# A change to a kernel

A Trainium2 kernel in Tile. Each change is traced through the code before it is run; then its result is given, and at the end why.

## The inputs

From the reference program:

~~~python
D_MODEL = 1024
BATCH = 1
SEQ = 256
DEPTH = 2
HEAD_DIM = 64
ROPE_THETA = 10000.0
EPS = 1e-6
Q_BLOCK = 128
A_HEADS = 4
MOBA_BLOCK = 256
MOBA_TOPK = 3
B_HEADS = 8
B_KV_HEADS = 2
WINDOW = 128
C_HEADS = 4
C_HALF = HEAD_DIM // 2
N_BRANCH = 3
D_FF = 2816
CONV_W = 3
A_W = A_HEADS * HEAD_DIM
B_QW = B_HEADS * HEAD_DIM
B_KVW = B_KV_HEADS * HEAD_DIM
C_W = C_HEADS * HEAD_DIM
IN_SIZES = (A_W, A_W, A_W, B_QW, B_KVW, B_KVW, C_W, C_W, C_W, N_BRANCH * D_MODEL)
IN_COLS = sum(IN_SIZES)
SPLIT_POINTS = tuple(np.cumsum(IN_SIZES)[:-1].tolist())
RWKV_HEADS = 8
RWKV_HEAD_DIM = 64
RWKV_WIDTH = RWKV_HEADS * RWKV_HEAD_DIM
DECAY_LORA = 64
AAA_LORA = 64
GATE_LORA = 128
RWKV_GN_EPS = 64e-5
RWKV_COLS = 3 * RWKV_WIDTH + DECAY_LORA + AAA_LORA + GATE_LORA
CONF_WIDTH = 256
CONF_CONV_WIDTH = 31
CONF_COLS = 2 * CONF_WIDTH
SHORT_WIDTH = 256
SHORT_CONV_WIDTH = 3
SHORT_COLS = 3 * SHORT_WIDTH
N_BRANCHES = 3
GATE_COLS = N_BRANCHES * D_MODEL
N_EXPERTS = 8
TOP_K = 2
def setup_inputs(seed=0):
    out = dict(first_inputs(seed))
    for name, value in second_inputs(seed + 1).items():
        if name != "x":
            out[name + "_2"] = value
    return out
def setup_inputs(seed=0):
    import zlib
    import numpy as np
    out = dict(_drawn_inputs(seed))
    spreads = {}
    factors = {'qn_a': 7.883,
     'kn_a': 8.0,
     'qn_b': 8.0,
     'kn_b': 8.0,
     'sinks': 7.046,
     'qn_c': 3.396,
     'kn_c': 3.256,
     'subln': 3.274,
     'conv_b': 4.725,
     'rwkv_w2_2': 8.0,
     'rwkv_a0_2': 5.546,
     'rwkv_k_k_2': 43.535,
     'rwkv_k_a_2': 7.489,
     'rwkv_ln_g_2': 30.483,
     'rwkv_ln_b_2': 29.517,
     'conf_dw_b_2': 5.206,
     'conf_ln_g_2': 21.696,
     'conf_ln_b_2': 23.408}
    for name, (base, spread) in spreads.items():
        noise = np.random.default_rng([zlib.crc32(name.encode()), seed]).standard_normal(out[name].shape)
        drawn = base * np.exp(spread * noise) if base else spread * noise
        out[name] = __import__('jax').numpy.asarray(drawn.astype(out[name].dtype))
    for name, factor in factors.items():
        out[name] = (out[name] * factor).astype(out[name].dtype)
    return out
~~~

## The kernel

This version passes the check below. Parts that the changes do not touch are left out, as marked.

~~~python
import math
from contextlib import ExitStack
import numpy as np
import concourse.bass as bass
import concourse.tile as tile
from concourse import mybir
from concourse._compat import with_exitstack
F32 = mybir.dt.float32
F32R = mybir.dt.float32r
I32 = mybir.dt.int32
AF = mybir.ActivationFunctionType
ALU = mybir.AluOpType
AX = mybir.AxisListType
PSUM = bass.MemoryType.PSUM
T = 256
D = 1024
FF = 2816
NEG = -1.0e30
RAW_BUFS = 3
TG_BUFS = 4
R2_BUFS = 39
S2_BUFS = 15
B4_BUFS = 7
M2_BUFS = 13
HL_BUFS = 3
ALPHA = (2.0 * 2) ** 0.25
DECAY_C = math.exp(-0.5)
BC1 = {}
_o = 0
for _n, _s in (("qn_a", 64), ("kn_a", 64), ("qn_b", 64), ("kn_b", 64), ("qn_c", 32), ("kn_c", 32),
               ("sinks", 8), ("lam_q1", 32), ("lam_k1", 32), ("lam_q2", 32), ("lam_k2", 32), ("subln", 64)):
    BC1[_n] = (_o, _o + _s)
    _o += _s
# ... lines 34 to 38 left out
for _n, _s in (("mu", 14), ("w0", 4), ("a0", 4), ("k_k", 4), ("k_a", 4), ("r_k", 4), ("ln_g", 4), ("ln_b", 4),
               ("dw", 62), ("dw_b", 2), ("cln_g", 2), ("cln_b", 2), ("sdw", 6)):
    COL2[_n] = (_o, _o + _s)
    _o += _s
COL2_N = _o
CST = {}
# ... lines 45 to 50 left out
CST_N = _o
def constants():
    c = np.zeros((128, CST_N), np.float32)
    def put(n, a):
        lo, hi = CST[n]
        c[:, lo:hi] = a
# ... lines 57 to 71 left out
    for b in (1, 2, 4, 8, 16, 32):
        rb, cb = s // b, t // b
        lev.append((rb % 2 == 1) & (cb == rb - 1))
    put("lev", np.concatenate(lev, 1))
    rb, cb = s, t
# ... lines 77 to 88 left out
    for dim in (64, 32):
# ... lines 90 to 92 left out
        cs, sn = np.cos(ang), np.sin(ang)
        rope.append(np.stack([np.concatenate([cs, cs], 1), np.concatenate([-sn, sn], 1)], 1))
    r = np.concatenate(rope, 2).reshape(2, 128, 2 * 96).transpose(1, 0, 2)
    return c, masks, bs.reshape(4, 256), np.ascontiguousarray(r, dtype=np.float32)
def units(w, kt, cols):
    k, n = w.shape[-2:]
    lead = w.shape[:-2]
    a = w.reshape(lead + (k // (128 * kt), kt, 128, n // cols, cols))
    nl = len(lead)
    a = a.transpose(tuple(range(nl)) + (nl + 3, nl, nl + 2, nl + 1, nl + 4))
    return np.ascontiguousarray(a).reshape(lead + (-1, 128, kt * cols))
def colvec(v):
    return np.ascontiguousarray(v.reshape(-1, 128).T)
QB_PERM = [0, 4, 1, 5, 2, 6, 3, 7]
def prep(inp):
# ... lines 108 to 117 left out
    wpb = a["w_pb"].reshape(2, 8, 64, D)[:, QB_PERM].reshape(2, 512, D)
    wp = units(np.concatenate([a["w_pa"], wpb, a["w_pc"]], 1), 8, 256)
    wo = units(a["w_out"], 2, 1024)
    wu = a["w_up"].reshape(2, D, 2, 22, 128).transpose(0, 1, 3, 2, 4).reshape(2, D, 2 * FF)
    wu = units(wu, 8, 256)
    wd = units(a["w_down"], 2, 1024)
    o["w1"] = np.concatenate(u + [g.reshape(2, 12, 128, 2048), wp, wo, wu, wd], 1)
    bc = [a[n][:, QB_PERM] if n == "sinks" else a[n] for n in BC1]
    o["bc1"] = np.concatenate(bc, 1)
# ... lines 127 to 134 left out
    g = units(wi[:, :, 3072:], 8, 256).reshape(2, 3, 4, 128, 2048).transpose(0, 2, 1, 3, 4)
    wp = units(np.concatenate([a["conf_w_o_2"], a["short_w_o_2"], a["rwkv_w_o_2"]], 1), 8, 256)
    wo = units(a["w_out_2"], 2, 1024)
    o["w2"] = np.concatenate([f, g.reshape(2, 12, 128, 2048), wp, wo], 1)
    gu = np.stack([a["ffn_w_gate_2"][0].reshape(D, 22, 128), a["ffn_w_up_2"][0].reshape(D, 22, 128)], 2)
    o["wf"] = np.concatenate([units(gu.reshape(D, 2 * FF), 8, 256), units(a["ffn_w_down_2"][0], 2, 1024)], 0)
    mg, mu_ = a["moe_w_gate_2"][0], a["moe_w_up_2"][0]
    blk = []
    for w in (mg, mu_):
        m = units(w[:, :, :2560], 4, 512).reshape(8, 5, 2, 128, 2048)
        t = units(w[:, :, 2560:], 8, 256)
        blk.append((m, t))
    main = np.stack([blk[0][0], blk[1][0]], 2).reshape(8, 20, 128, 2048)
    tail = np.concatenate([blk[0][1], blk[1][1]], 1)
# ... lines 149 to 155 left out
    for i in range(2):
        c = [colvec(a["rwkv_mu_2"][i])]
        for n in ("w0", "a0", "k_k", "k_a", "r_k", "ln_g", "ln_b"):
            c.append(colvec(a[f"rwkv_{n}_2"][i].reshape(-1)))
        c.append(a["conf_dw_2"][i].reshape(31, 2, 128).transpose(2, 1, 0).reshape(128, 62))
        for n in ("dw_b", "ln_g", "ln_b"):
            c.append(colvec(a[f"conf_{n}_2"][i]))
        c.append(a["short_dw_2"][i].reshape(3, 2, 128).transpose(2, 1, 0).reshape(128, 6))
        cols.append(np.concatenate(c, 1))
    o["col2"] = np.stack(cols)
    o["bc2"] = np.stack([a["ln1_g_2"], a["ln1_b_2"], a["ln2_g_2"], a["ln2_b_2"]], 1)
# ... lines 167 to 169 left out
class Kern:
    def __init__(self, ctx, tc, aps):
        self.tc, self.nc, self.a = tc, tc.nc, aps
        nc = self.nc
        E = ctx.enter_context
        self.cp = E(tc.tile_pool(name="cp", bufs=1))
        self.dp = E(tc.tile_pool(name="dp", bufs=1, space=bass.MemoryType.DRAM))
        self.nwp = 0
        self.mp = E(tc.tile_pool(name="mp", bufs=1))
        self.ps = E(tc.tile_pool(name="ps", bufs=1, space=PSUM))
        self.cst = self.cp.tile([128, CST_N], F32, name="cst")
        nc.gpsimd.dma_start(self.cst, aps["cst"])
        self.eps = {}
    def weights(self, ctx, raw, hl):
        self.wp = ctx.enter_context(self.tc.tile_pool(name="wp%d" % self.nwp, bufs=1))
        self.nwp += 1
        self.raw_bufs, self.hl_bufs = raw, hl
    def c(self, n):
        lo, hi = CST[n]
        return self.cst[:, lo:hi]
    def acc(self, shape, nm="acc"):
        return self.ps.tile(shape, F32, name="acc", bufs=4)
    def mmt(self, shape):
        return self.ps.tile(shape, F32, name="mm", bufs=2)
    def trt(self, shape):
        return self.ps.tile(shape, F32, name="tr", bufs=2)
    def unit(self, src, halves=(0, 1)):
        nc = self.nc
        raw = self.wp.tile([128, 2048], F32, name="wraw", bufs=self.raw_bufs)
        sl = slice(1024 * halves[0], 1024 * halves[-1] + 1024)
        nc.sync.dma_start(raw[:, sl], src[:, sl])
        hl = {}
        for n in halves:
            s = slice(1024 * n, 1024 * n + 1024)
            h = self.wp.tile([128, 1024], F32R, name="wh", bufs=self.hl_bufs)
            l = self.wp.tile([128, 1024], F32R, name="wl", bufs=self.hl_bufs)
            nc.scalar.activation(h, raw[:, s], AF.Copy)
            nc.vector.tensor_tensor(l, raw[:, s], h.bitcast(F32), op=ALU.subtract)
            hl[n] = (h, l)
        def get(c0, n):
            h, l = hl[c0 // 1024]
            c0 %= 1024
            return h[:, c0:c0 + n], l[:, c0:c0 + n]
        return get
    def mm3(self, out, st, mv, start, stop):
        nc = self.nc
        nc.tensor.matmul(out, st[0], mv[0], start=start, stop=False)
        nc.tensor.matmul(out, st[0], mv[1], start=False, stop=False)
        nc.tensor.matmul(out, st[1], mv[0], start=False, stop=stop)
    def split(self, h, l, src, scale=None):
        nc = self.nc
        if scale is None:
            nc.scalar.activation(h, src, AF.Copy)
            nc.vector.tensor_tensor(l, src, h.bitcast(F32), op=ALU.subtract)
        elif isinstance(scale, float):
            nc.scalar.activation(h, src, AF.Copy, scale=scale)
            nc.vector.scalar_tensor_tensor(l, src, scale, h.bitcast(F32), op0=ALU.mult, op1=ALU.subtract)
        else:
            nc.scalar.activation(h, src, AF.Identity, scale=scale)
            nc.vector.scalar_tensor_tensor(l, src, scale, h.bitcast(F32), op0=ALU.mult, op1=ALU.subtract)
    def rsq(self, ss, n, eps, name):
        nc = self.nc
        shp = list(ss.shape)
        big = shp[-1] > 16
        name, nb = ("big", 1) if big else (name, 2)
        v = self.mp.tile(shp, F32, name=name + "_v", bufs=nb)
        s = self.mp.tile(shp, F32, name=name + "_s", bufs=nb)
        r = self.mp.tile(shp, F32, name=name + "_r", bufs=nb)
        nc.vector.tensor_scalar(v, ss, 1.0 / n, eps, op0=ALU.mult, op1=ALU.add)
        nc.scalar.activation(s, v, AF.Sqrt)
        nc.vector.reciprocal(r, s)
        nc.vector.tensor_tensor(s, r, r, op=ALU.mult)
        nc.vector.tensor_tensor(s, s, v, op=ALU.mult)
        nc.vector.tensor_scalar(s, s, -0.5, 1.5, op0=ALU.mult, op1=ALU.add)
        nc.vector.tensor_tensor(r, r, s, op=ALU.mult)
        return r
    def transpose_x(self, src, gain=None):
        nc = self.nc
        h = self.mp.tile([128, 8, T], F32R, name="xTh", bufs=1)
        l = self.mp.tile([128, 8, T], F32R, name="xTl", bufs=1)
        for k2 in range(4):
            p = self.trt([128, 2, 2, 128])
            for k in range(2):
                for a in range(2):
                    nc.tensor.transpose(p[:, k, a, :], src[a, k2 // 2][:, (2 * (k2 % 2) + k) * 128:(2 * (k2 % 2) + k + 1) * 128],
                                        self.c("ident"))
            if gain is None:
                self.split(h[:, 2 * k2:2 * k2 + 2, :], l[:, 2 * k2:2 * k2 + 2, :], p.rearrange("p k a t -> p k (a t)"))
            else:
                for k in range(2):
                    kk = 2 * k2 + k
                    self.split(h[:, kk, :], l[:, kk, :], p[:, k].rearrange("p a t -> p (a t)"), gain[:, kk:kk + 1])
        return h, l
    def rms_T(self, x, gain):
        nc = self.nc
        s4 = self.mp.tile([128, 4], F32, name="ss4", bufs=2)
# ... lines 266 to 269 left out
        ss = self.mp.tile([128, 2], F32, name="ss", bufs=2)
# ... lines 271 to 278 left out
    def s2(self):
        return self.mp.tile([128, 512], F32, name="s2", bufs=S2_BUFS)
    def s2v(self):
        return self.s2().rearrange("p (a b) -> p a b", a=2)
    def load_x(self):
        self.x = {}
        for a in range(2):
            for h in range(2):
                self.x[a, h] = self.s2()
                self.nc.sync.dma_start(self.x[a, h], self.a["x"][a * 128:a * 128 + 128, h * 512:h * 512 + 512])
    def ws(self, out, u, xT, kts, col, cols=256, k0=0):
        for n, k in enumerate(kts):
            self.mm3(out, u(k * cols + col, 128), (xT[0][:, k0 + n], xT[1][:, k0 + n]),
                     n == 0, n == len(kts) - 1)
    def tgt(self):
        return self.gp.tile([128, 2, T], F32, name="tg", bufs=self.tg_bufs)
    def gate(self, src):
        u = self.unit(src)
        tg = self.tgt()
        p = self.mmt([128, 2, T])
        for m in range(2):
            self.ws(p[:, m], u, self.xT, range(8), m * 128)
        self.nc.scalar.activation(tg, p, AF.Tanh, scale=0.5)
        return tg
    def merge(self, m, u, yT, k0, kn, tg, acc=True):
        nc = self.nc
        p = self.trt([128, 2, T])
        for f in range(2):
            self.ws(p[:, f], u, yT, range(k0, k0 + kn), f * 128)
        nc.vector.scalar_tensor_tensor(tg, tg, 1.0, p, op0=ALU.add, op1=ALU.mult)
        if m is None:
            return tg
        nc.vector.tensor_tensor(m, m, tg, op=ALU.add)
        return m
    def w_out(self, srcs, ms):
        accs = [self.acc([128, 512]) for _ in range(4)]
        for j, s in enumerate(srcs):
            m = ms(j)
            mh, ml = self.hl_pair()
            self.split(mh, ml, m, 0.5)
            self.xs_unit(accs, self.unit(s), (mh, ml), j == 0, j == len(srcs) - 1)
        return accs
    def xs_unit(self, accs, u, xT, first, last):
        for k in range(2):
            for a in range(2):
                for hf in range(2):
                    ts = slice(a * 128, a * 128 + 128)
                    self.mm3(accs[2 * a + hf], (xT[0][:, k, ts], xT[1][:, k, ts]), u(k * 1024 + hf * 512, 512),
                             first and k == 0, last and k == 1)
    def norm_rope(self, ps, a, nh, d, ct, st, dst):
# ... lines 329 to 332 left out
        ss = self.ap_.tile([128, 16], F32, name="hss", bufs=2)
# ... lines 334 to 340 left out
        hh = nh // g
        t2 = sq
        v4 = lambda z, lo, hi: z[:, :n].rearrange("p (g h d) -> p g h d", g=g, d=d)[:, :, :, lo:hi]
        bc = lambda z, lo, hi: z[:, :, None, lo:hi].to_broadcast([128, g, hh, hi - lo])
        nc.vector.tensor_tensor(v4(dst, 0, d), v4(xn, 0, d), bc(ct, 0, d), op=ALU.mult)
        nc.vector.tensor_tensor(v4(t2, 0, d // 2), v4(xn, d // 2, d), bc(st, 0, d // 2), op=ALU.mult)
        nc.vector.tensor_tensor(v4(t2, d // 2, d), v4(xn, 0, d // 2), bc(st, d // 2, d), op=ALU.mult)
        nc.vector.tensor_tensor(dst[:, :n], dst[:, :n], t2[:, :n], op=ALU.add)
    def rope_tabs(self, bc):
        nc = self.nc
        rp = self.ap_.tile([128, 2, 2 * 96], F32, name="rope", bufs=1)
        nc.gpsimd.dma_start(rp, self.a["rope"])
        tabs = {}
        for nm, d, gl in (("a", 64, ("qn_a", "kn_a")), ("b", 64, ("qn_b",)), ("bk", 64, ("kn_b",)),
                          ("c", 32, ("qn_c", "kn_c"))):
            ct = self.ap_.tile([128, 2, len(gl), d], F32, name="ct" + nm, bufs=1)
            st = self.ap_.tile([128, 2, len(gl), d], F32, name="st" + nm, bufs=1)
            tab = rp.rearrange("p a (s e) -> p a s e", s=2)
            o = 0 if d == 64 else 64
            for gi, g in enumerate(gl):
# ... lines 361 to 369 left out
    def heads4(self, heads, masks, scale, sink=None):
        nc = self.nc
        mx = self.ap_.tile([128, 4, 2], F32, name="mx", bufs=2)
        nb = self.ap_.tile([128, 4, 2], F32, name="nb", bufs=2)
        den = self.ap_.tile([128, 4, 2], F32, name="den", bufs=2)
        r = self.ap_.tile([128, 4, 2], F32, name="rden", bufs=2)
        P = self.ap_.tile([128, 4, 384], F32, name="P", bufs=2)
        for h, (q, k) in enumerate(heads):
# ... lines 378 to 380 left out
            for t, sl in enumerate((slice(0, 128), slice(128, 384))):
                nc.vector.tensor_tensor_reduce(P[:, h, sl], s[:, sl], masks[:, sl], 1.0, NEG, op0=ALU.add, op1=ALU.max,
                                               accum_out=mx[:, h, t:t + 1])
        if sink is None:
            nc.vector.tensor_scalar(nb, mx, -scale, None, op0=ALU.mult)
        else:
            sk = sink[:, :, None].to_broadcast([128, 4, 2])
            nc.vector.scalar_tensor_tensor(nb, mx, scale, sk, op0=ALU.mult, op1=ALU.max)
            nc.vector.tensor_scalar(nb, nb, -1.0, None, op0=ALU.mult)
        for h in range(4):
            for t, sl in enumerate((slice(0, 128), slice(128, 384))):
                nc.scalar.activation(P[:, h, sl], P[:, h, sl], AF.Exp, scale=scale, bias=nb[:, h, t:t + 1],
                                     accum_out=den[:, h, t:t + 1])
        if sink is not None:
            es = self.ap_.tile([128, 4, 2], F32, name="es", bufs=2)
# ... lines 396 to 400 left out
    def pT(self, p, eng):
        nc = self.nc
        t = self.trt([128, 3, 128])
        for b in range(3):
            nc.tensor.transpose(t[:, b, :], p[:, b * 128:(b + 1) * 128], self.c("ident"))
        o = self.ap_.tile([128, 3, 128], F32, name="pT", bufs=3)
        if eng:
            nc.scalar.activation(o, t, AF.Copy)
        else:
            nc.vector.tensor_copy(o, t)
        return o
    def attn_layer(self, i):
        nc, a_ = self.nc, self.a
        w = a_["w1"]
        ctx = ExitStack()
        with ctx:
            self.weights(ctx, 3, 4)
            self.ap_ = ctx.enter_context(self.tc.tile_pool(name="ap%d" % i, bufs=1))
            self.gp, self.tg_bufs = self.ap_, 12
            col = self.ap_.tile([128, COL1_N], F32, name="col1", bufs=1)
            nc.gpsimd.dma_start(col, a_["col1"][i])
            bc = self.ap_.tile([128, BC1_N], F32, name="bc1", bufs=1)
            nc.gpsimd.dma_start(bc, a_["bc1"][i:i + 1].to_broadcast([128, BC1_N]))
            B = lambda n: bc[:, BC1[n][0]:BC1[n][1]]
            tabs = self.rope_tabs(bc)
            masks = self.ap_.tile([128, 2, 384], F32, name="masks", bufs=1)
            nc.gpsimd.dma_start(masks, a_["masks"])
            lp = self.ap_.tile([128, 2, 32], F32, name="lp", bufs=1)
            l2 = self.ap_.tile([128, 2], F32, name="l2", bufs=1)
            nlam = self.ap_.tile([128, 1], F32, name="nlam", bufs=1)
# ... lines 431 to 437 left out
            sg = self.ap_.tile([128, 64], F32, name="sg", bufs=1)
# ... lines 439 to 441 left out
            V = self.ap_.tile([128, 2, 640], F32, name="V", bufs=1)
            QA = self.ap_.tile([128, 5, T], F32, name="Q", bufs=2)
            QB = self.ap_.tile([128, 5, T], F32, name="Q", bufs=2)
            QC = self.ap_.tile([128, 5, T], F32, name="Q", bufs=2)
            def to_T(src, nb, dst, b0, a):
                p = self.trt([128, nb, 128])
                for b in range(nb):
                    nc.tensor.transpose(p[:, b], src[:, b * 128:(b + 1) * 128], self.c("ident"))
                nc.scalar.activation(dst[:, b0:b0 + nb, a * 128:(a + 1) * 128], p, AF.Copy)
            for g in range(4):
                us = [self.unit(w[i, 2 * g + kh]) for kh in range(2)]
# ... lines 453 to 478 left out
            yh = self.ap_.tile([128, 8, T], F32R, name="yTh", bufs=1)
            yl = self.ap_.tile([128, 8, T], F32R, name="yTl", bufs=1)
            self.yT = (yh, yl)
            def hd(Q, qb, kb, base, n):
                return Q[base:base + n, qb, :], Q[base:base + n, kb, :]
            def plain(heads, mk, scale, sink, vcols, kt0):
                P, r = self.heads4(heads, masks[:, mk], scale, sink)
                for t, sl in enumerate((slice(0, 128), slice(128, 384))):
                    nc.vector.tensor_tensor(P[:, :, sl], P[:, :, sl],
# ... lines 488 to 505 left out
            for hp in range(2):
                P, r = self.heads4([hd(QC, hp, 2 + hp, 32 * c, 32) for c in range(4)], masks[:, 0],
                                   32 ** -0.5, None)
                rl = self.ap_.tile([128, 4, 2], F32, name="rl", bufs=2)
# ... lines 510 to 525 left out
            ss = self.ap_.tile([128, 8], F32, name="ycs", bufs=1)
# ... lines 527 to 536 left out
            self.split(yh[:, 6:8], yl[:, 6:8], p.rearrange("p b a t -> p b (a t)"))
            tg = [[self.gate(w[i, 9 + 3 * j + b]) for b in range(3)] for j in range(4)]
            def merged(j):
                u = self.unit(w[i, 21 + j])
                m = None
                for b, (k0, kn) in enumerate(((0, 2), (2, 4), (6, 2))):
                    m = self.merge(m, u, tuple(z[:, k0:k0 + kn] for z in self.yT), k0, kn, tg[j][b])
                return m
            self.hl_pair = lambda: [self.ap_.tile([128, 2, T], F32R, name=n, bufs=1) for n in ("mh", "ml")]
            accs = self.w_out([w[i, 25 + j] for j in range(4)], merged)
            for a in range(2):
                for hf in range(2):
                    nc.vector.tensor_tensor(self.x[a, hf], self.x[a, hf], accs[2 * a + hf], op=ALU.add)
    def mlp_layer(self, i):
        nc, a_ = self.nc, self.a
        w = a_["w1"]
        ctx = ExitStack()
        self.weights(ctx, 4, 7)
        fp = ctx.enter_context(self.tc.tile_pool(name="fp%d" % i, bufs=1))
        col = fp.tile([128, COL1_N], F32, name="col1", bufs=1)
        nc.gpsimd.dma_start(col, a_["col1"][i])
        cw = col[:, COL1["conv_w"][0]:COL1["conv_w"][1]]
        cb = col[:, COL1["conv_b"][0]:COL1["conv_b"][1]]
        with ctx:
            xT = self.rms_T(self.x, col[:, COL1["mlp_norm"][0]:COL1["mlp_norm"][1]])
            accs = [self.acc([128, 512]) for _ in range(4)]
            for j in range(22):
# ... lines 564 to 568 left out
                for m in range(2):
                    f = 2 * j + m
                    nc.scalar.activation(y[:, m], p[:, m], AF.Identity, scale=cw[:, 88 + f:89 + f], bias=cb[:, f:f + 1])
                    for s in (1, 2):
                        nc.vector.scalar_tensor_tensor(y[:, m, s:], p[:, m, :T - s],
                                                       cw[:, (2 - s) * 44 + f:(2 - s) * 44 + f + 1], y[:, m, s:],
                                                       op0=ALU.mult, op1=ALU.add)
                if j % 2 == 0:
                    gt = (fp.tile([128, 2, T], F32R, name="gh", bufs=2), fp.tile([128, 2, T], F32R, name="gl", bufs=2))
# ... lines 578 to 584 left out
    def glu(self, fp, g, v, gh, gl):
        nc = self.nc
        n = g.shape[-1]
        th = fp.tile([128, n], F32, name="th", bufs=2)
        nc.scalar.activation(th, g, AF.Tanh, scale=0.5)
        nc.vector.scalar_tensor_tensor(th, th, 1.0, g, op0=ALU.add, op1=ALU.mult)
        nc.vector.scalar_tensor_tensor(th, th, 0.5, v, op0=ALU.mult, op1=ALU.mult)
        self.split(gh, gl, th)
    def fm_pair(self, u, xT):
        p = self.mmt([128, 2, T])
        for m in range(2):
            self.ws(p[:, m], u, xT, range(8), m * 128)
        return p
    def conv_fm(self, dst, src, taps, n, bias=None):
        nc = self.nc
        if bias is None:
            nc.scalar.activation(dst, src, AF.Identity, scale=taps[:, n - 1:n])
        else:
            nc.scalar.activation(dst, src, AF.Identity, scale=taps[:, n - 1:n], bias=bias)
        for s in range(1, n):
            nc.vector.scalar_tensor_tensor(dst[:, s:], src[:, :T - s], taps[:, n - 1 - s:n - s], dst[:, s:],
                                           op0=ALU.mult, op1=ALU.add)
    def hybrid_layer(self, i):
        nc, a_ = self.nc, self.a
        w = a_["w2"]
        ctx = ExitStack()
        with ctx:
            self.weights(ctx, 2, 3)
            rp = self.rp = ctx.enter_context(self.tc.tile_pool(name="rp%d" % i, bufs=1))
            self.gp, self.tg_bufs = rp, 14
            col = rp.tile([128, COL2_N], F32, name="col2", bufs=1)
            nc.gpsimd.dma_start(col, a_["col2"][i])
            C = lambda n: col[:, COL2[n][0]:COL2[n][1]]
            lora = rp.tile([128, 2, 512], F32, name="lora", bufs=1)
            nc.gpsimd.dma_start(lora, a_["lora"][i].rearrange("p (s n) -> p s n", s=2))
            bsel = rp.tile([4, 2, 128], F32, name="bsel", bufs=1)
            nc.gpsimd.dma_start(bsel, a_["bsel"].rearrange("p (f m) -> p f m", f=2))
            hc = rp.tile([128, 14 + 8 + 8 + 62 + 4], F32, name="hc", bufs=1)
            om, hw0, ha0 = hc[:, 0:14], hc[:, 14:18], hc[:, 18:22]
            hka, oka, dwh = hc[:, 22:26], hc[:, 26:30], hc[:, 30:92]
            hlg, hlb = hc[:, 92:94], hc[:, 94:96]
            V = nc.vector
# ... lines 627 to 630 left out
            V.tensor_scalar(oka, C("k_a"), -0.5, 1.0, op0=ALU.mult, op1=ALU.add)
            V.tensor_scalar(dwh, C("dw"), 0.5, None, op0=ALU.mult)
            V.tensor_scalar(hlg, C("cln_g"), 0.5, None, op0=ALU.mult)
            V.tensor_scalar(hlb, C("cln_b"), 0.5, None, op0=ALU.mult)
            rst = rp.tile([128, 512], F32, name="rst", bufs=1)
# ... lines 636 to 638 left out
            spill = self.dp.tile([128, 4, 512], F32, name="spill", bufs=1)
# ... lines 640 to 642 left out
            ytiles = lambda: (rp.tile([128, 4, T], F32R, name="yTh", bufs=1), rp.tile([128, 4, T], F32R, name="yTl", bufs=1))
            yT2 = yh, yl = ytiles()
            def shifted(p, f0, dst):
                for m in range(2):
                    f = f0 + m
                    nc.scalar.activation(dst[:, m], p[:, m], AF.Identity, scale=om[:, f:f + 1])
                    V.scalar_tensor_tensor(dst[:, m, 1:], p[:, m, :T - 1], C("mu")[:, f:f + 1], dst[:, m, 1:],
                                           op0=ALU.mult, op1=ALU.add)
            pq = self.s2v()
            shifted(self.fm_pair(self.unit(w[i, 0]), xT), 12, pq)
            nc.scalar.activation(pq[0:64, 0], pq[0:64, 0], AF.Tanh)
            nc.scalar.activation(pq[:, 1], pq[:, 1], AF.Tanh, scale=0.5)
            V.tensor_scalar(pq[:, 1], pq[:, 1], 1.0, 0.5, op0=ALU.add, op1=ALU.mult)
            finals = []
            for g in range(2):
                tl = []
                for n, f0 in ((1, 4), (2, 0), (3, 8)):
                    t = rp.tile([128, 2, T], F32, name="krv"[n - 1] + "t", bufs=1)
                    shifted(self.fm_pair(self.unit(w[i, 3 * g + n]), xT), f0 + 2 * g, t)
                    tl.append(t)
                finals.append(self.rwkv_group(g, ytiles, tl[1], tl[0], tl[2], pq, lora, bsel, rst, C, hw0, ha0, hka, oka))
            th = self.tgt()
            p = self.fm_pair(self.unit(w[i, 7]), xT)
            nc.scalar.activation(th, p, AF.Tanh, scale=0.5)
            p = self.fm_pair(self.unit(w[i, 8]), xT)
            u = self.tgt()
            V.scalar_tensor_tensor(u, th, 1.0, p, op0=ALU.add, op1=ALU.mult)
            cv = self.tgt()
            for m in range(2):
                self.conv_fm(cv[:, m], u[:, m], dwh[:, 31 * m:31 * m + 31], 31, C("dw_b")[:, m:m + 1])
            gc = self.tgt()
            nc.scalar.activation(gc, self.fm_pair(self.unit(w[i, 9]), xT), AF.Copy)
            p = self.fm_pair(self.unit(w[i, 10]), xT)
            q = self.tgt()
            V.tensor_tensor(q, gc, p, op=ALU.mult)
            sy = self.tgt()
            for m in range(2):
                self.conv_fm(sy[:, m], q[:, m], C("sdw")[:, 3 * m:3 * m + 3], 3)
            p = self.fm_pair(self.unit(w[i, 11]), xT)
            V.tensor_tensor(sy, sy, p, op=ALU.mult)
            self.split(yh[:, 2:4], yl[:, 2:4], sy)
            mu = self.trt([128, T])
            for m in range(2):
                nc.tensor.matmul(mu, self.c("ones"), cv[:, m], start=m == 0, stop=m == 1)
            d = self.tgt()
            for m in range(2):
                V.scalar_tensor_tensor(d[:, m], mu, -1.0 / 256, cv[:, m], op0=ALU.mult, op1=ALU.add)
            sq = self.tgt()
            nc.scalar.activation(sq, d, AF.Square)
            vr = self.trt([128, T])
            for m in range(2):
                nc.tensor.matmul(vr, self.c("ones"), sq[:, m], start=m == 0, stop=m == 1)
            r = self.rsq(vr, 256, 1e-5, "cf")
            V.tensor_tensor(d, d, r[:, None, :].to_broadcast([128, 2, T]), op=ALU.mult)
            th = self.tgt()
            z = self.tgt()
            for m in range(2):
                nc.scalar.activation(th[:, m], d[:, m], AF.Tanh, scale=hlg[:, m:m + 1], bias=hlb[:, m:m + 1])
                nc.scalar.activation(z[:, m], d[:, m], AF.Identity, scale=C("cln_g")[:, m:m + 1],
                                     bias=C("cln_b")[:, m:m + 1])
            V.scalar_tensor_tensor(z, th, 1.0, z, op0=ALU.add, op1=ALU.mult)
            self.split(yh[:, 0:2], yl[:, 0:2], z, 0.5)
            ms, tg0 = [], []
            for j in range(4):
                tg0.append(self.gate(w[i, 12 + 3 * j]))
                t1, t2 = [self.gate(w[i, 13 + 3 * j + b]) for b in range(2)]
                u = self.unit(w[i, 24 + j], (0,))
                m = self.merge(None, u, tuple(z[:, 0:2] for z in yT2), 0, 2, t1)
                ms.append(self.merge(m, u, tuple(z[:, 2:4] for z in yT2), 2, 2, t2))
            for fin in finals:
                fin()
            def merged(j):
                u = self.unit(w[i, 24 + j], (1,))
                return self.merge(ms[j], u, self.yT, 4, 4, tg0[j])
            self.hl_pair = lambda: [rp.tile([128, 2, T], F32R, name="m2", bufs=M2_BUFS) for n in range(2)]
            accs = self.w_out([w[i, 28 + j] for j in range(4)], merged)
            for n, k in enumerate(self.x):
                self.x[k] = self.s2()
                nc.gpsimd.dma_start(self.x[k], spill[:, n])
        self.post_ln(i, 0, accs)
    def rwkv_group(self, g, ytiles, r, k, v, pq, lora, bsel, rst, C, hw0, ha0, hka, oka):
        nc, V, rp = self.nc, self.nc.vector, self.rp
        HF = (slice(0, 64), slice(64, 128))
        fc = lambda z: z.rearrange("p f (c t) -> p (f c) t", t=64)
        big = lambda n: rp.tile([128, 8, 128], F32, name="b4", bufs=B4_BUFS)
        med = lambda n: rp.tile([128, 8, 64], F32, name="m2", bufs=M2_BUFS)
        def lo(sl, x):
            p = self.acc([128, 2, T])
            for m in range(2):
                f = 2 * g + m
                nc.tensor.matmul(p[:, m], lora[sl, x, f * 128:(f + 1) * 128], pq[sl, x], start=True, stop=True)
            return p
        F = range(2 * g, 2 * g + 2)
        p = lo(slice(0, 64), 0)
        tz = self.s2v()
        for m, f in enumerate(F):
            nc.scalar.activation(tz[:, m], p[:, m], AF.Tanh, scale=0.5, bias=hw0[:, f:f + 1])
        p = lo(slice(64, 128), 0)
        ta = self.s2v()
        for m, f in enumerate(F):
            nc.scalar.activation(ta[:, m], p[:, m], AF.Tanh, scale=0.5, bias=ha0[:, f:f + 1])
        V.tensor_scalar(tz, tz, 1.0, -0.5 * DECAY_C, op0=ALU.add, op1=ALU.mult)
        L = self.s2v()
# ... lines 746 to 748 left out
        nc.scalar.activation(Pi, L, AF.Exp)
        nc.scalar.activation(Pv, L, AF.Exp, scale=-1.0)
        PC = rp.tile([128, 8, 1], F32, name="PC", bufs=2)
        V.tensor_copy(PC, fc(Pi)[:, :, 63:64])
# ... lines 753 to 758 left out
        rn = rp.tile([4, T], F32, name="rn", bufs=1)
        t8 = rp.tile([4, T], F32, name="t8", bufs=1)
# ... lines 761 to 771 left out
        for m, f in enumerate(F):
            nc.scalar.activation(kp[:, m], ta[:, m], AF.Identity, scale=hka[:, f:f + 1], bias=oka[:, f:f + 1])
        V.tensor_tensor(kp, kp, k, op=ALU.mult)
        V.scalar_tensor_tensor(ta, ta, 1.0, kk, op0=ALU.add, op1=ALU.mult)
        BE, KR = big("BE"), big("KR")
# ... lines 777 to 789 left out
        MN = []
        for h, sl in enumerate(HF):
            mn = big("MN%d" % h)
            for q in range(2):
                p = self.acc([128, 4, 128])
                for c in range(4):
                    nc.tensor.matmul(p[:, c], BE[sl, 4 * q + c], KR[sl, 4 * q + c], start=True, stop=True)
                V.tensor_tensor(mn[:, 4 * q:4 * q + 4], p, mk[:, None, :].to_broadcast([128, 4, 128]), op=ALU.mult)
            MN.append(mn)
        ident = self.c("ident")
        BT = big("BT")
# ... lines 801 to 811 left out
        SV = [med("SV%d" % h) for h in range(2)]
# ... lines 813 to 819 left out
        eye = self.c("eye2")
        b8 = lambda z: z[:, None, :].to_broadcast([128, 8, 64])
        Ti, TT = med("Ti"), med("TT")
        def tiles(out, lhs, rhs):
            for c in range(8):
                for h, sl in enumerate(HF):
                    nc.tensor.matmul(out[sl, c], lhs(h, sl, c), rhs(h, sl, c), start=True, stop=True)
# ... lines 827 to 829 left out
        p = self.acc([128, 8, 64])
        tiles(p, lambda h, sl, c: MN[h][sl, c, 0:64], lambda h, sl, c: eye[sl])
        V.tensor_tensor(Ti, p, b8(lev[:, 0]), op=ALU.mult)
        V.tensor_tensor(Ti, Ti, b8(eye), op=ALU.add)
        for l in range(1, 6):
            p = self.acc([128, 8, 64])
            tiles(p, lambda h, sl, c: MN[h][sl, c, 0:64], lambda h, sl, c: Ti[sl, c])
            X = med("X")
            V.tensor_tensor(X, p, b8(lev[:, l]), op=ALU.mult)
            p2 = self.acc([128, 8, 64])
            if l < 5:
                p = self.acc([128, 8, 64])
                tiles(p, lambda h, sl, c: TT[sl, c], lambda h, sl, c: X[sl, c])
            tiles(p2, lambda h, sl, c: X[sl, c], lambda h, sl, c: TT[sl, c])
            if l < 5:
                V.tensor_tensor(Ti, Ti, p, op=ALU.add)
            V.tensor_tensor(TT, TT, p2, op=ALU.add)
        KT = med("KT")
        p = self.acc([128, 8, 64])
        tiles(p, lambda h, sl, c: Kt[sl, c], lambda h, sl, c: TT[sl, c])
        nc.scalar.activation(KT, p, AF.Copy)
        W = med("W")
# ... lines 852 to 858 left out
        S = None
        cf = lambda z, c: z.rearrange("p (f c) t -> p f c t", f=2)[:, :, c]
        for c in range(4):
            p = self.acc([128, 2, 64])
# ... lines 863 to 870 left out
            if c < 3:
# ... lines 872 to 875 left out
                Sn = rp.tile([128, 2, 64], F32, name="S", bufs=3)
# ... lines 877 to 890 left out
            if c < 3:
                S = Sn
# ... lines 893 to 900 left out
        for m, f in enumerate(F):
            nc.scalar.activation(ob[:, m], ob[:, m], AF.Identity, scale=C("ln_g")[:, f:f + 1], bias=C("ln_b")[:, f:f + 1])
        V.tensor_tensor(ob, ob, bv, op=ALU.add)
        V.tensor_tensor(ob, ob, lo(slice(0, 128), 1), op=ALU.mult)
        def final():
            if g == 0:
                self.yT = ytiles()
            self.split(self.yT[0][:, 2 * g:2 * g + 2], self.yT[1][:, 2 * g:2 * g + 2], ob)
        return final
    def head_sum(self, sq):
        s = self.trt([4, T])
        sel = self.c("sel4").rearrange("p (f h) -> p f h", f=2)
        for m in range(2):
            self.nc.tensor.matmul(s, sel[:, m], sq[:, m], start=m == 0, stop=m == 1)
        return s
    def head_bcast(self, bsel, r):
        p = self.acc([128, 2, T])
        for m in range(2):
            self.nc.tensor.matmul(p[:, m], bsel[:, m], r, start=True, stop=True)
        return p
    def post_ln(self, i, n, accs):
# ... lines 922 to 930 left out
        mv = mp.tile([128, 2, 2], F32, name="mv", bufs=2)
        for a in range(2):
            st = mp.tile([128, 2, 6], F32, name="bnst", bufs=2)
            for hf in range(2):
                if accs is not None:
                    V.scalar_tensor_tensor(x[a, hf], x[a, hf], ALPHA, accs[2 * a + hf], op0=ALU.mult, op1=ALU.add)
                V.bn_stats(st[:, hf], x[a, hf])
# ... lines 938 to 940 left out
            for hf in range(2):
                xv = x[a, hf]
                V.scalar_tensor_tensor(xv, xv, mv[:, a, 0:1], gb[0, hf], op0=ALU.subtract, op1=ALU.mult)
                V.scalar_tensor_tensor(xv, xv, r[:, a:a + 1], gb[1, hf], op0=ALU.mult, op1=ALU.add)
    def ffn_layer(self, i):
        nc = self.nc
        w = self.a["wf"]
        ctx = ExitStack()
        with ctx:
            self.weights(ctx, 4, 7)
            fp = ctx.enter_context(self.tc.tile_pool(name="ff", bufs=1))
            xT = self.transpose_x(self.x)
            accs = [self.acc([128, 512]) for _ in range(4)]
            for j in range(22):
                p = self.fm_pair(self.unit(w[j]), xT)
                if j % 2 == 0:
                    gt = (fp.tile([128, 2, T], F32R, name="gh", bufs=2), fp.tile([128, 2, T], F32R, name="gl", bufs=2))
                self.glu(fp, p[:, 0], p[:, 1], gt[0][:, j % 2], gt[1][:, j % 2])
                if j % 2 == 1:
                    self.xs_unit(accs, self.unit(w[22 + j // 2]), gt, j == 1, j == 21)
        self.post_ln(i, 1, accs)
    def moe_layer(self, i):
        nc, V, a_ = self.nc, self.nc.vector, self.a
        w = a_["wm"]
        x = self.x
        xp = x
        xT = self.transpose_x(xp)
        ctx = ExitStack()
        with ctx:
            self.weights(ctx, 4, 4)
            ep = self.ep = ctx.enter_context(self.tc.tile_pool(name="ep", bufs=1))
            t_ = lambda shape, n, dt=F32, b=1: ep.tile(shape, dt, name=n, bufs=b)
            rr = t_([128, 8, 8], "rr")
            nc.gpsimd.dma_start(rr, a_["router"].rearrange("p (k e) -> p k e", k=8))
            rh, rl = t_([128, 8, 8], "rh", F32R), t_([128, 8, 8], "rl", F32R)
            self.split(rh, rl, rr)
            lg = t_([128, 2, 8], "lg")
            p = self.trt([128, 2, 8])
            for a in range(2):
# ... lines 980 to 1023 left out
            xh = self.mp.tile([128, 2, D], F32R, name="xTh", bufs=1)
            xl = self.mp.tile([128, 2, D], F32R, name="xTl", bufs=1)
            for a in range(2):
                for h in range(2):
                    sl = slice(h * 512, h * 512 + 512)
                    self.split(xh[:, a, sl], xl[:, a, sl], xp[a, h])
                    nc.scalar.activation(xp[a, h], xp[a, h], AF.Copy, scale=ALPHA)
            regs = [nc.values_load(cnt[0:1, e:e + 1], min_val=0, max_val=T) for e in range(8)]
            for e in range(8):
# ... lines 1033 to 1037 left out
    def r2(self, *shape):
        t = self.ep.tile([128, 512], F32R, name="r2", bufs=R2_BUFS)
        if len(shape) == 2:
            return t.rearrange("p (a b) -> p a b", a=shape[0])
        return t
    def expert(self, e, w, xs, pos, We, xp, nb):
# ... lines 1044 to 1046 left out
        for b in range(nb):
            d = ep.tile([128, 2, 128], F32R, name="Dm", bufs=3)
            for a in range(2):
                V.tensor_scalar(d[:, a], self.c("iota"), pos[b][:, a, e:e + 1], None, op0=ALU.is_equal)
            Dm.append(d)
            p = self.trt([128, 2, 128])
            for a in range(2):
                nc.tensor.transpose(p[:, a], d[:, a].bitcast(F32), self.c("ident"))
            t = ep.tile([128, 2, 128], F32R, name="Et", bufs=3)
            nc.scalar.activation(t, p, AF.Copy)
            Et.append(t)
        xg = [[], []]
        kp = 4 // nb
# ... lines 1060 to 1071 left out
        GT = []
# ... lines 1073 to 1099 left out
        py = [[self.mmt([128, 512]) if b == 0 else self.acc([128, 512]) for hf in range(2)] for b in range(nb)]
# ... lines 1101 to 1122 left out
    def block2(self, layers, nof=False):
        for i in layers:
            self.hybrid_layer(i)
            if nof:
                return
            if i == 0:
                self.ffn_layer(i)
            else:
                self.moe_layer(i)
    def store_x(self, out):
        for (a, h), t in self.x.items():
            self.nc.sync.dma_start(out[a * 128:a * 128 + 128, h * 512:h * 512 + 512], t)
    def block1(self, layers):
        for i in layers:
            self.attn_layer(i)
            self.mlp_layer(i)
@with_exitstack
def tile_kernel(ctx, tc, aps, out, b1=(0, 1), b2=(0, 1), nof=False):
    k = Kern(ctx, tc, aps)
    k.load_x()
    k.block1(b1)
    k.block2(b2, nof)
    k.store_x(out)
def kernel(**inputs):
    import concourse.bacc as _bacc
    from concourse.bass_utils import run_bass_kernel_spmd as _run
    arrays = prep(inputs)
    nc = _bacc.Bacc("TRN2", target_bir_lowering=False, num_devices=1)
    aps = {n: nc.dram_tensor(f"in_{n}_dram", v.shape, mybir.dt.from_np(v.dtype), kind="ExternalInput").ap()
           for n, v in arrays.items()}
    out = nc.dram_tensor("out_0_dram", (T, D), F32, kind="ExternalOutput").ap()
    with tile.TileContext(nc) as tc:
        tile_kernel(tc, aps, out)
    r = _run(nc, [{f"in_{n}_dram": v for n, v in arrays.items()}], core_ids=[0])
    return r.results[0]["out_0_dram"].reshape(1, T, D)
~~~

## The check

Each version is built for the chip and then run in the instruction-level simulator with its race detector on. The run must end, and the outputs must be finite and agree with the reference within bounds. A version can fail by a data race, a semaphore race, a deadlock, NaN or inf, wrong values, a read of memory that it has not written, or a refusal by the build. The simulator fills memory that was never written with NaN and refuses most reads of bytes that still belong to an earlier tile. Tile gives a tile its slot at its first write; tiles of one tag take their slots in the order in which the code first writes them, while other ready work may be reordered; a deadlock over slots is found when the kernel is built.

## Change 1, to the kernel above

~~~diff
--- before.py
+++ after.py
@@ -21,6 +21,7 @@
 R2_BUFS = 39
 S2_BUFS = 15
 B4_BUFS = 7
+NG1 = 4
 M2_BUFS = 13
 HL_BUFS = 3
 ALPHA = (2.0 * 2) ** 0.25
@@ -667,9 +668,6 @@
             p = self.fm_pair(self.unit(w[i, 8]), xT)
             u = self.tgt()
             V.scalar_tensor_tensor(u, th, 1.0, p, op0=ALU.add, op1=ALU.mult)
-            cv = self.tgt()
-            for m in range(2):
-                self.conv_fm(cv[:, m], u[:, m], dwh[:, 31 * m:31 * m + 31], 31, C("dw_b")[:, m:m + 1])
             gc = self.tgt()
             nc.scalar.activation(gc, self.fm_pair(self.unit(w[i, 9]), xT), AF.Copy)
             p = self.fm_pair(self.unit(w[i, 10]), xT)
@@ -681,6 +679,11 @@
             p = self.fm_pair(self.unit(w[i, 11]), xT)
             V.tensor_tensor(sy, sy, p, op=ALU.mult)
             self.split(yh[:, 2:4], yl[:, 2:4], sy)
+            tg = [[self.gate(w[i, 12 + 3 * j + b]) for b in range(3)] for j in range(NG1)]
+            cv = self.tgt()
+            for m in range(2):
+                self.conv_fm(cv[:, m], u[:, m], dwh[:, 31 * m:31 * m + 31], 31, C("dw_b")[:, m:m + 1])
+            tg += [[self.gate(w[i, 12 + 3 * j + b]) for b in range(3)] for j in range(NG1, 4)]
             mu = self.trt([128, T])
             for m in range(2):
                 nc.tensor.matmul(mu, self.c("ones"), cv[:, m], start=m == 0, stop=m == 1)
@@ -702,18 +705,16 @@
                                      bias=C("cln_b")[:, m:m + 1])
             V.scalar_tensor_tensor(z, th, 1.0, z, op0=ALU.add, op1=ALU.mult)
             self.split(yh[:, 0:2], yl[:, 0:2], z, 0.5)
-            ms, tg0 = [], []
+            ms = []
             for j in range(4):
-                tg0.append(self.gate(w[i, 12 + 3 * j]))
-                t1, t2 = [self.gate(w[i, 13 + 3 * j + b]) for b in range(2)]
                 u = self.unit(w[i, 24 + j], (0,))
-                m = self.merge(None, u, tuple(z[:, 0:2] for z in yT2), 0, 2, t1)
-                ms.append(self.merge(m, u, tuple(z[:, 2:4] for z in yT2), 2, 2, t2))
+                m = self.merge(None, u, tuple(z[:, 0:2] for z in yT2), 0, 2, tg[j][1])
+                ms.append(self.merge(m, u, tuple(z[:, 2:4] for z in yT2), 2, 2, tg[j][2]))
             for fin in finals:
                 fin()
             def merged(j):
                 u = self.unit(w[i, 24 + j], (1,))
-                return self.merge(ms[j], u, self.yT, 4, 4, tg0[j])
+                return self.merge(ms[j], u, self.yT, 4, 4, tg[j][0])
             self.hl_pair = lambda: [rp.tile([128, 2, T], F32R, name="m2", bufs=M2_BUFS) for n in range(2)]
             accs = self.w_out([w[i, 28 + j] for j in range(4)], merged)
             for n, k in enumerate(self.x):
~~~

### Trace

1. The diff, hunk by hunk.
- Hunk 1 adds the constant `NG1 = 4`. No memory is touched.
- Hunk 2 removes `cv = self.tgt()` and its two `conv_fm` calls from just after `u`. The tag is "tg" in pool `rp`.
- Hunk 3, after the split of `sy`, adds gates for `j in range(NG1)` with three each, then `cv` and its convolutions, then gates for `range(NG1, 4)`. It touches tag "tg", PSUM tag "mm", and the weight tags "wraw", "wh" and "wl".
- Hunk 4 takes the gates out of the merge loop. The merges now read `tg[j][1]`, `tg[j][2]` and `tg[j][0]`.

2. Names and indices. `range(NG1)` with NG1 = 4 gives j = 0..3, and `range(NG1, 4)` is empty, so the last `tg +=` adds nothing. The gate sources are `w[i, 12 + 3 * j + b]`: j=0 gives 12, 13, 14; j=1 gives 15, 16, 17; j=3 gives 21, 22, 23. The removed code read 12+3j for `tg0` and 13+3j, 14+3j for t1 and t2, so `tg[j][0]`, `[1]`, `[2]` match one for one. Unit 24+j remains the first projection unit. Indices close.

3. Is `u` still the same tile when the moved `conv_fm(cv[:, m], u[:, m], ...)` reads it? Between its write and that read, `hybrid_layer` rebinds `gc`, `p`, `q`, `sy`. The `u` inside `gate` is a local of that method. `u = self.unit(w[i, 24 + j], (0,))` comes later. The bytes come from `V.scalar_tensor_tensor(u, th, 1.0, p, ...)`, so the value is right, but `u` now stays live through all the gates.

4. PSUM and weights for the moved gates. Each gate takes one `mmt([128, 2, T])`, 2 × 256 × 4 = 2048 bytes, one bank, from a tag with two slots. The Tanh into `tg` reads and so ends each one. Weights use `self.unit(src)` with raw 2 and hl 3: one raw tile, then two h/l pairs consumed by the same gate's matmuls. One h and one l per half are used, the same sequence as every other full unit. No gate's product depends on a later tile, so these slots turn over. `xT` was already the operand of units 7 to 11. Closes.

5. Operand legality. The moved `conv_fm` works on SBUF tiles with ScalarE and VectorE. The gate's ScalarE activation reads PSUM, which the Trainium skill's PSUM page permits. The shapes are unchanged. No pool's declared count grows: `self.gp, self.tg_bufs = rp, 14` is untouched, so there is no space sum to redo.

6. The remaining place is the "tg" tag: 14 slots, with lifetimes now longer. The first writes after the two `rwkv_group` calls run in this order: `th`, `u`, `gc`, `q`, `sy`, twelve gates, `cv`, `d`, `sq`, second `th`, `z`. Each tile holds its slot until its last accessor has finished.
- `th`: last read by the write of `u`. Then free.
- `gc`: last read by `V.tensor_tensor(q, gc, p, ...)`. Then free.
- `q`: last read by the short convolution into `sy`. Then free.
- `sy`: last read by `self.split(yh[:, 2:4], yl[:, 2:4], sy)`. Then free.
- `u`: still needed by the moved convolution.
So before the first gate only `u` has to remain: 1 slot.

7. The gates by hand. Gate 1 (j=0, b=0) makes 2 live. Gate 6 (j=1, b=2) makes 7. Gate 12 (j=3, b=2) makes 13. All fit. `cv` makes 14, which exactly fills the tag, and its convolution can run. After the last tap of the m=1 convolution `u` is released: 12 gates + `cv` = 13.

8. Next is `d`, first written by `V.scalar_tensor_tensor(d[:, m], mu, -1.0 / 256, cv[:, m], ...)`. It needs a slot while `cv` is read: 12 + `cv` + `d` = 14. Fits. After m=1, `cv` has no further reader (the `mu` matmuls precede it), so 13 remain. `sq` is written by the Square of `d`: 12 + `d` + `sq` = 14. Fits. The `vr` matmuls end `sq`: 13 remain.

9. The second `th` is first written by `activation(th[:, m], d[:, m], AF.Tanh, ...)` at m=0: 12 + `d` + `th` = 14. Then `z` is first written in the same trip by `activation(z[:, m], d[:, m], AF.Identity, ...)`. That makes 12 + `d` + `th` + `z` = 15 against 14 slots. Can any of the 14 go first?

10. Could `d` go? Its last readers are the `z` activations themselves, at m=0 and m=1, so its release follows the write that needs the slot. Could `th` go? Its reader is `V.scalar_tensor_tensor(z, th, 1.0, z, ...)`, which reads and writes `z` and so also follows. Neither can yield.

11. Could a gate go?
- `tg[j][1]` is used by `merge(None, u, ...[:, 0:2]..., tg[j][1])`. The product reads `yh[:, 0:2]`, which `self.split(yh[:, 0:2], yl[:, 0:2], z, 0.5)` writes from `z`.
- `tg[j][2]` is multiplied by a product of the 2:4 half, which does not need `z`. Its last access, however, is `nc.vector.tensor_tensor(m, m, tg, op=ALU.add)`, with `m` being the merged `tg[j][1]`, so it also waits for `z`.
- `tg[j][0]` is last used in `merged(j)`, whose final add goes into `ms[j]`, itself that merged tile.
All twelve are held until `z` exists.

12. Could reordering help? Tiles of one tag take their slots in code order, and every release above hangs on `z` by data, not by priority. Unseen lines of `hybrid_layer` could only add holders of the tag, not remove any of these fourteen. The old order made the gates after `z` and kept only four `tg0`, up to four `ms` and a passing `t2`, so it never came near 15. The cycle is: `z` waits for a slot; each holder waits for `z`.

13. Weighing. Values, indices, PSUM use and operand rules all close. The tag "tg" needs 15 slots out of 14 at the first write of `z` in the first hybrid layer, on every schedule. The expected outcome is a deadlock over slots, found while the kernel is built, before any data is computed.

Verdict before the run: it deadlocks (chance of passing: 3 in 100).

### Result

The version deadlocked.

~~~text
DeadlockException: Deadlock detected!
Tile yTh_11603 (needed by I-11605, InstActivation from kernel.py::223) is waiting for a slot of tag 'yTh' (without tag= or offset=, a tile's tag is its name) of pool 'rp0' (bufs=1); all of that tag's slots are held by yTh_8691.
Tile wraw_11650 (needed by I-11651, InstDMACopy from kernel.py::201) is waiting for a slot of tag 'wraw' (without tag= or offset=, a tile's tag is its name) of pool 'wp4' (bufs=2); all of that tag's slots are held by wraw_11568, wraw_11613.
Tile wh_11570 (needed by I-11572, InstActivation from kernel.py::207) is waiting for a slot of tag 'wh' (without tag= or offset=, a tile's tag is its name) of pool 'wp4' (bufs=3); all of that tag's slots are held by wh_11465, wh_11500, wh_11535.
Tile tg_11455 (needed by I-11457, InstActivation from kernel.py::704) is waiting for a slot of tag 'tg' (without tag= or offset=, a tile's tag is its name) of pool 'rp0' (bufs=14); all of that tag's slots are held by tg_10647, tg_10708, tg_10769, tg_10830, tg_10891, tg_10952, tg_11013, tg_11074, tg_11135, tg_11196, tg_11257, tg_11318, tg_11435, tg_11454.
If the tiles on a line above must be live at the same time, raise bufs= for their tag or give some of them another tag.
  line 1155, in kernel: with tile.TileContext(nc) as tc:
~~~

## Trying a fix

Steps 9 to 12 found this. The `tg` line's holders tg_10647 to tg_11318 are the twelve gates; tg_11435 and tg_11454 are `d` and `th`, and tg_11455 is `z`. The repair can save one slot: `z` can overwrite `d`, since each half's last other reader is the Tanh before it.

~~~diff
--- before.py
+++ after.py
@@ -699,5 +699,5 @@
             V.tensor_tensor(d, d, r[:, None, :].to_broadcast([128, 2, T]), op=ALU.mult)
             th = self.tgt()
-            z = self.tgt()
+            z = d
             for m in range(2):
                 nc.scalar.activation(th[:, m], d[:, m], AF.Tanh, scale=hlg[:, m:m + 1], bias=hlb[:, m:m + 1])
~~~

At the second `th` the tag holds twelve gates, `d` and `th`, exactly 14, and no tile of the tag is requested afterwards. No pool grows. The Identity becomes in-place on half m after Tanh has read that half, the same form as the in-place activation on `ob`, so values stay. The yTh, wraw and wh waits should clear with `z`. The remaining risk is a further wait hidden behind this one, with the tag left without spare slots. Chance of passing: 91 in 100.

The patched version passed the check.

The pass confirms that `z` in the bytes of `d` removes the wait at 14 slots; it was not run on a chip. The patch cures the fault and keeps all twelve gates ahead of the convolution. It gives up the separate copy of `d`, so each half's Identity must follow its Tanh, and it leaves the tag full at `th`. Another place, not run here, is `NG1 = 3`, with the last gates moved below the split of `z`: nine gates, `d`, `th` and `z` then make 12.

## Why change 1 failed

Tag `tg` has 14 slots (`self.gp, self.tg_bufs = rp, 14`), and a tile keeps its slot until its last accessor is done. Before the change the gates came after `z`, so at its first write none of them held a slot. Later, in program order, at most 4 `tg0` + 4 merged tiles + 1 `t2` = 9 had to be live at once.

On a chip. The build stops while the instructions are being ordered, so no program exists and nothing reaches a chip.

The trace in hindsight. Steps 9 to 12 decided it, and the printed wait bears them out.

Step 6's count of one live tile before the gates, and step 12's remark on unseen lines, rested partly on left-out code. The printed list of holders settles what mattered: at the write of `z` there is no further `tg` holder. The three other waiting tags were not forecast as separate lines. They likely followed from the same wait, and the patched version, which changes only where `z` lives, built without them. No second fault showed.

To carry over. When a change moves producers ahead of a chain that allocates from the same tag, count the live tiles at each first write in the chain, and check whether any holder's last reader depends on the tile that is waiting.
